# A change to a kernel

A Trainium2 kernel in Tile. Each change is traced through the code before it is run; then its result is given, and at the end why.

## The inputs

From the reference program:

~~~python
D_MODEL = 1024
BATCH = 1
SEQ = 256
DEPTH = 1
NSA_HEADS = 8
NSA_KV_GROUPS = 2
NSA_GROUP = NSA_HEADS // NSA_KV_GROUPS
NSA_HEAD_DIM = 64
ROPE_DIM = NSA_HEAD_DIM // 4
ROPE_THETA = 500000.0
CMP_BLOCK = 32
CMP_STRIDE = 16
CMP_HIDDEN = 256
SLC_BLOCK = 64
SLC_TOPK = 16
WINDOW = 512
Q_BLOCK = 128
RET_HEADS = 4
RET_QK_DIM = 128
RET_V_DIM = 256
RET_CHUNK = 128
RET_ROPE_THETA = 10000.0
D_FF = 2816
CONV_WIDTH = 3
EPS = 1e-6
NEG = -1e30
NSA_Q_W = NSA_HEADS * NSA_HEAD_DIM
NSA_KV_W = NSA_KV_GROUPS * NSA_HEAD_DIM
RET_QK_W = RET_HEADS * RET_QK_DIM
RET_V_W = RET_HEADS * RET_V_DIM
IN_SPLITS = (NSA_Q_W, 6 * NSA_KV_W, 3 * NSA_HEADS, RET_QK_W, RET_QK_W, RET_V_W, RET_V_W, 2 * D_MODEL)
IN_PROJ_W = sum(IN_SPLITS)
DEPTH_2 = 2
N_HEADS_A = 8
D_COMP_A = 32
D_V_A = 2 * D_COMP_A
WIDTH_A = N_HEADS_A * D_V_A
ROPE_DIMS = D_COMP_A // 4
WIDTH_B = 512
CONV_WIDTH_2 = 31
N_GROUPS_C = 4
GROUP_C = 128
WIDTH_C = N_GROUPS_C * GROUP_C
N_BRANCH = 3
def setup_inputs(seed=0):
    out = dict(first_inputs(seed))
    for name, value in second_inputs(seed + 1).items():
        if name != "x":
            out[name + "_2"] = value
    return out
def setup_inputs(seed=0):
    import zlib
    import numpy as np
    out = dict(_drawn_inputs(seed))
    spreads = {}
    factors = {'cmp_pe_k': 8.0,
     'cmp_pe_v': 8.0,
     'ret_gn_w': 6.322,
     'norm_ffn_w': 2.777,
     'ffn_conv_b': 4.691,
     'qnorm_g_2': 5.899,
     'knorm_g_2': 6.627,
     'lambda_q1_2': 8.0,
     'lambda_q2_2': 5.48,
     'subln_g_2': 6.386,
     'conv_b_2': 3.434,
     'conv_ln_g_2': 5.611,
     'conv_ln_b_2': 6.351,
     'b_gate_2': 8.0,
     'norm2_g_2': 3.185}
    for name, (base, spread) in spreads.items():
        noise = np.random.default_rng([zlib.crc32(name.encode()), seed]).standard_normal(out[name].shape)
        drawn = base * np.exp(spread * noise) if base else spread * noise
        out[name] = jnp.asarray(drawn.astype(out[name].dtype))
    for name, factor in factors.items():
        out[name] = (out[name] * factor).astype(out[name].dtype)
    return out
~~~

## The kernel

This version passes the check below. Parts that the changes do not touch are left out, as marked.

~~~python
import math
from contextlib import ExitStack
import numpy as np
import concourse.bass as bass
import concourse.tile as tile
from concourse import mybir
F32 = mybir.dt.float32
F32R = mybir.dt.float32r
BF16 = mybir.dt.bfloat16
AF = mybir.ActivationFunctionType
ALU = mybir.AluOpType
AX = mybir.AxisListType
S, D = 256, 1024
NT = S // 128
KD = D // 128
EPS = 1e-6
NEG = -1e30
FF = 2816
NF = FF // 128
LEAD_PAIRS = 2
CMP_AT = 9
WHOLE = 2
HEAD_ORDER = [g * 4 + p for p in range(4) for g in range(2)]
def _rows(w, k0, k1):
    return w[k0 * 128:k1 * 128].reshape(k1 - k0, 128, -1).transpose(1, 0, 2)
def _token_major(w, step=2):
    nk = w.shape[0] // 128
    return [(_rows(w, k, k + step).reshape(128, -1), 0) for k in range(0, nk, step)]
def _feature_major(w):
    nk, nf = w.shape[0] // 128, w.shape[1] // 128
    per = 8 // nk
    t = w.reshape(nk, 128, nf, 128).transpose(1, 2, 0, 3)
    return [(t[:, f:f + per].reshape(128, -1), 0) for f in range(0, nf, per)]
def _pairs(w, half):
    nk, nf = w.shape[0] // 128, half // 128
    t = w.reshape(nk, 128, 2, nf, 128).transpose(1, 3, 2, 0, 4)
    return [(t[:, f, g].reshape(128, -1), 0) for f in range(nf) for g in range(2)]
def _ffn_up(w):
    out = []
    for i in range(LEAD_PAIRS):
        out += _token_major(np.concatenate([w[:, g * FF + i * 128:g * FF + i * 128 + 128] for g in range(2)], 1), 4)
    return out + _pairs(w, FF)[2 * LEAD_PAIRS:]
WHOLES = {1024: 2, 0: 4}
def _whole(units, c):
    n = WHOLES.get(c, 0)
    return units[:len(units) - n] + [(t, WHOLE) for t, _ in units[len(units) - n:]]
# ... lines 47 to 58 left out
    lin = out + ret
# ... lines 60 to 84 left out
def _cols(v):
    return np.asarray(v).reshape(-1, 128).T
# ... lines 87 to 97 left out
    parts = {}
# ... lines 99 to 106 left out
    def tok(v):
        return v.reshape(2, 128, -1).transpose(1, 0, 2)
    def angles(inv):
        a = (t.astype(np.float32)[:, None] * inv[None].astype(np.float32)).astype(np.float64)
        return tok(np.cos(a)), tok(np.sin(a))
# ... lines 112 to 135 left out
def params(a):
    parts = {}
    def pe(v):
        return v.reshape(16, 128).T
# ... lines 140 to 144 left out
    for l in range(2):
# ... lines 146 to 149 left out
        parts[f"sg{l}"] = np.tile(a["subln_g_2"][l], 2)[:, None]
        parts[f"bg{l}"] = _cols(a["b_gate_2"][l])
    return _join(parts)
def row_vectors(a):
    big = [a["norm_mix_w"][0], a["norm_ffn_w"][0], a["norm_final_w"], a["norm1_g_2"][0], a["norm2_g_2"][0],
           a["norm1_g_2"][1], a["norm2_g_2"][1], a["ret_gn_w"][0].reshape(-1)]
    small = []
    for l in range(2):
        small += [a["qnorm_g_2"][l], a["knorm_g_2"][l], a["subln_g_2"][l],
                  a["lambda_q1_2"][l], a["lambda_q2_2"][l], a["lambda_k1_2"][l], a["lambda_k2_2"][l]]
    return np.concatenate(big + small).astype(np.float32)
class Metered:
    def __init__(self, engine, cost):
        self.engine, self.cost, self.spent = engine, cost, 0.0
    def __getattr__(self, name):
        f = getattr(self.engine, name)
        def call(out, *args, **kw):
            self.spent += self.cost(name, out, args)
            return f(out, *args, **kw)
        return call
def _width(ap):
    return math.prod(ap.shape[1:])
def vector_cost(name, out, args):
    return 0.065 + _width(args[0] if name == "tensor_reduce" else out) / 960
def tensor_cost(name, out, args):
    passes = 4 if args[0].dtype == F32 and name == "matmul" else 1
    return max(_width(out) * passes, 128) / 2400
class Engines:
    def __init__(self, nc):
        self.vector, self.tensor = Metered(nc.vector, vector_cost), Metered(nc.tensor, tensor_cost)
        self.scalar, self.gpsimd, self.sync = nc.scalar, nc.gpsimd, nc.sync
class Body:
    RING, STAGE = 8, 5
    START = 0
    def __init__(self, ctx, tc, units, coff, poff, x, wts, cst, prm, rows, out):
        self.ctx, self.tc, self.nc = ctx, tc, Engines(tc.nc)
        self.units, self.coff, self.poff = units, coff, poff
        self.xin, self.wts, self.cst, self.prm, self.rows, self.out = x, wts, cst, prm, rows, out
        self.n = 0
        self.bg = []
        self.pending = None
        self.norming = None
        self.offs = np.concatenate([[0], np.cumsum([128 * u[0] for u in units])])
        self.fetched = self.split_to = 0
        self.look = self.STAGE
        self.raws, self.open, self.lows, self.held = {}, [], [], []
        self.ready, self.taken = ([], []), ([], [])
    def nm(self, s):
        self.n += 1
        return f"{s}_{self.n}"
    def pool(self, name, bufs=1, psum=False, ctx=None):
        kw = dict(space=bass.MemoryType.PSUM) if psum else {}
        return (ctx or self.ctx).enter_context(
            self.tc.tile_pool(name=name, bufs=bufs, reuse_waits="tile", **kw))
    def t(self, pool, shape, tag, dt=F32, bufs=None):
        kw = {} if bufs is None else dict(bufs=bufs)
        return pool.tile(shape, dt, tag=tag, name=self.nm(tag), **kw)
    def stage(self):
        if len(self.open) >= self.STAGE:
            if not self.open[-self.STAGE][1]:
                self.low()
            assert self.open[-self.STAGE][1]
        e = [self.t(self.wp, [128, 1024], "stage", bufs=self.STAGE), False]
        self.open.append(e)
        return e
    def fetch(self):
        while (self.fetched < min(len(self.units), self.split_to + self.look)
# ... lines 217 to 220 left out
            w = self.units[i][0]
            self.nc.sync.dma_start(e[0][:, :w], bass.AP(tensor=self.wts.tensor,
                                                        offset=self.wts.offset + int(self.offs[i]), ap=[[w, 128], [1, w]]))
    def low(self):
        for hi, lo, e, w in self.lows:
            self.nc.vector.tensor_tensor(lo, e[0][:, :w], hi.bitcast(F32), op=ALU.subtract)
            e[1] = True
        self.lows = []
    def split(self):
        i = self.split_to
        n = len(self.held)
        if i == len(self.units):
            return False
        w, kind = self.units[i]
        if kind != WHOLE and n >= self.RING and not self.held[n - self.RING][2]:
            return False
        self.fetch()
        if i not in self.raws:
            return False
        e = self.raws.pop(i)
        self.split_to += 1
# ... lines 242 to 244 left out
        hi = self.t(self.wp, [128, 1024], "whi", F32R, bufs=self.RING)[:, :w]
        lo = self.t(self.wp, [128, 1024], "wlo", F32R, bufs=self.RING)[:, :w]
# ... lines 247 to 252 left out
    def advance(self):
        self.low()
        self.fetch()
        behind = sum(len(r) for r in self.ready) < 6 and self.norming is None
        for _ in range(2 if behind else 1):
            if not self.split():
                return
    def take(self, kind=0):
        while not self.ready[kind]:
            assert self.split()
            self.low()
        u = self.ready[kind].pop(0)
        if any(x[0] is u[0] for x in self.lows):
            self.low()
        self.taken[kind].append(u)
        return u[:2]
    def done(self, n=1, kind=0):
        for _ in range(n):
            u = self.taken[kind].pop(0)
            if u[1] is None:
                u[2][1] = True
            u[2] = True
    def tick(self):
        self.steps(0)
        self.advance()
        for prio in (1, 2, 3):
            self.steps(prio)
    def steps(self, prio):
        for g in [g for g in self.bg if g[3] == prio]:
            g[2] += g[1]
            while g[2] >= 1 and g in self.bg:
                g[2] -= 1
                if next(g[0], self) is self:
                    self.bg.remove(g)
    def spread(self, gen, rate=1.0, prio=2):
        g = [gen, rate, 0.0, prio]
        self.bg.append(g)
        return g
    def finish(self, *jobs):
        for g in jobs:
            if g in self.bg:
                for _ in g[0]:
                    pass
                self.bg.remove(g)
    def job(self, *fns, prio=0):
        def gen():
            for f in fns:
                if f:
                    f()
                yield
        return self.spread(gen(), prio=prio)
    def norm_step(self):
        if self.norming is not None and next(self.norming, self) is self:
            self.norming = None
    def ps(self, tag, dt=F32):
        return self.t(self.pp, [128, 512], tag, dt, bufs=self.psb[tag])
    def hi(self, hi, src, scale=None):
        self.nc.scalar.activation(hi, src, AF.Copy, **({} if scale is None else dict(scale=scale)))
    def lo(self, hi, lo, src, scale=None):
        nc = self.nc
        if scale is None:
            nc.vector.tensor_tensor(lo, src, hi.bitcast(F32), op=ALU.subtract)
        else:
            nc.vector.scalar_tensor_tensor(lo, src, scale, hi.bitcast(F32), op0=ALU.mult, op1=ALU.subtract)
    def mm3(self, out, lh, ll, rh, rl, start, stop):
        mm = self.nc.tensor.matmul
        mm(out, lh, rh, start=start, stop=False)
        mm(out, lh, rl, start=False, stop=False)
        mm(out, ll, rh, start=False, stop=stop)
    def rsqrt(self, out, ss, n, count):
        nc = self.nc
        nc.gpsimd.tensor_scalar(out, ss, 1.0 / count, EPS, op0=ALU.mult, op1=ALU.add)
        nc.gpsimd.tensor_tensor(out, out, self.mhalf[:, :n], op=ALU.pow)
    def col_bcast(self, i, pool=None, parts=1):
        t = self.t(pool or self.gp, [128, D], "gbc")
        n = D // parts
        for j in range(parts):
            self.nc.sync.dma_start(t[:, j * n:(j + 1) * n],
                                   bass.AP(tensor=self.rows.tensor, offset=self.rows.offset + i * D + j * n,
                                           ap=[[0, 128], [1, n]]))
            yield t
    def load_cols(self, pool, src, off, names, tag):
        a = off[names[0]][0]
        b = off[names[-1]][0] + off[names[-1]][1]
        t = self.t(pool, [128, b - a], tag)
        self.nc.sync.dma_start(t, src[:, a:b])
        return [t[:, off[n][0] - a:off[n][0] - a + off[n][1]] for n in names]
    def act_pair(self):
        return self.act("acth"), self.act("actl")
    def act(self, tag, dt=F32R):
        return self.t(self.ap_, [128, KD, S], tag, dt, bufs=2)
    def transpose4(self, src, hi, lo, tb, j0, n=4, scale=None, src0=None):
        p = self.ps("s")
        s0 = j0 if src0 is None else src0
        for j in range(n):
            self.nc.tensor.transpose(p[:, j * 128:(j + 1) * 128], src[:, (s0 + j) * 128:(s0 + j + 1) * 128], self.ident)
        d = (slice(None), slice(j0, j0 + n), slice(tb * 128, (tb + 1) * 128))
        pv = p[:, :n * 128].rearrange("p (j t) -> p j t", j=n)
        return lambda: self.hi(hi[d], pv, scale), lambda: self.lo(hi[d], lo[d], pv, scale), pv
    def norm_steps(self, g_fin=None, whole=False):
        nc = self.nc
        stt, act = nc.vector.scalar_tensor_tensor, nc.scalar.activation
        if whole:
            self.whole = self.act("acth", F32)
        acts = self.acts = self.act_pair()
        rest = []
        g, pend = self.next_gain, self.pending
        es, rs = [None] * NT, {}
        half = [slice(i * 512, (i + 1) * 512) for i in range(2)]
        def square(tb, i):
            if es[tb] is None:
                es[tb] = self.stage()
                rs[tb] = self.t(self.sm, [128, 4], "ss", bufs=4), self.t(self.sm, [128, 2], "rs", bufs=4)
            e, ss = es[tb][0][:, half[i]], rs[tb][0]
            xs = self.x[:, tb, half[i]]
            if g_fin is None:
                act(e, xs, AF.Square, scale=1.0 / 32, accum_out=ss[:, i:i + 1])
            else:
                nc.vector.tensor_tensor(e, xs, g_fin[:, half[i]], op=ALU.mult)
                act(pend[tb][i], xs, AF.Square, scale=1.0 / 32, accum_out=ss[:, i:i + 1])
                act(pend[tb][i], e, AF.Square, scale=1.0 / 32, accum_out=ss[:, 2 + i:3 + i])
        def add(tb, i):
            if pend:
                xs = self.x[:, tb, half[i]]
                nc.vector.tensor_tensor(xs, xs, pend[tb][i], op=ALU.add)
# ... lines 378 to 388 left out
        def scale(tb):
            for i in range(2):
                e = es[tb][0][:, half[i]]
                src, r = (self.x[:, tb, half[i]], 0) if g_fin is None else (e, 1)
                stt(e, src, rs[tb][1][:, r:r + 1], g[:, half[i]], op0=ALU.mult, op1=ALU.mult)
        def final(tb):
            if g_fin is not None:
                for i in range(2):
                    xs = self.x[:, tb, half[i]]
                    stt(xs, xs, rs[tb][1][:, 0:1], g_fin[:, half[i]], op0=ALU.mult, op1=ALU.mult)
        def turn(tb, i):
            *fs, p = self.transpose4(es[tb][0], *acts, tb, 4 * i)
            if whole:
                rest.append(lambda: act(self.whole[:, 4 * i:4 * i + 4, tb * 128:tb * 128 + 128], p, AF.Copy))
            return fs
        add(0, 0)
# ... lines 405 to 431 left out
        for _ in range(self.START):
# ... lines 433 to 441 left out
        es[1][1] = True
        for f in rest:
            f()
        for tb in range(NT):
# ... lines 446 to 450 left out
    def load_gain(self):
        i = next(self.gains, None)
        self.next_gain = None if i is None else next(self.col_bcast(i))
    def lin_tok(self, n, consume, lead=False, tag="lin"):
        hi, lo = self.acts
        p = [self.ps(tag) for _ in range(NT)]
        ws = {}
        def block(todo):
            for i, (tb, k) in enumerate(todo):
                u = k // 2
                if u not in ws:
                    ws[u] = [w if w is None else w[:, :2 * n].rearrange("p (k n) -> p k n", k=2) for w in self.take()]
                wh, wl = ws[u]
                s = slice(tb * 128, (tb + 1) * 128)
                if wl is None:
                    self.nc.tensor.matmul(p[tb][:, :n], self.whole[:, k, s], wh[:, k % 2], start=k == 0, stop=k == KD - 1)
                else:
                    self.mm3(p[tb][:, :n], hi[:, k, s], lo[:, k, s], wh[:, k % 2], wl[:, k % 2], k == 0, k == KD - 1)
                if k == KD - 1:
                    consume(tb, p[tb][:, :n])
                if lead and i == 1 and (tb, k) == (0, 5):
                    self.norm_step()
                if lead and (tb, k) == (1, 3) or not lead and (tb, k) in ((1, 1), (1, 3)):
                    self.done()
                if (tb, k) == (1, KD - 1):
                    self.done(3 if lead else 2)
            if lead and todo[-1] == (0, KD - 1):
                self.norm_step()
            self.tick()
        if lead:
            for tb in range(NT):
                for k in range(0, KD, 4):
                    block([(tb, k + i) for i in range(4)])
        else:
            for k in range(0, 4, 2):
                block([(tb, k + i) for tb in range(NT) for i in range(2)])
            for tb in range(NT):
                block([(tb, 4 + i) for i in range(4)])
    def lin_feat(self, acts, nk, groups, consume, start=0, tag="lin"):
        hi, lo = acts
        for g in range(start, groups):
            p = self.ps(tag).rearrange("p (f t) -> p f t", f=2)
            for f in range(2):
                if nk == KD or f == 0:
                    wh, wl = [w if w is None else w.rearrange("p (f k n) -> p f k n", k=nk, n=128) for w in self.take()]
                i = 0 if nk == KD else f
                for k in range(nk):
                    if wl is None:
                        self.nc.tensor.matmul(p[:, f], wh[:, i, k], self.whole[:, k], start=k == 0, stop=k == nk - 1)
                    else:
                        self.mm3(p[:, f], wh[:, i, k], wl[:, i, k], hi[:, k], lo[:, k], k == 0, k == nk - 1)
                if nk == KD or f == 1:
                    self.done()
                    if f == 1:
                        consume(g, p)
                    self.tick()
    def lin_res(self, acts, nk, g_fin=None, whole=False):
        hi, lo = acts
        final = self.next_gain is None
        cols = [[(0, 512), (512, 512)], [(0, 512), (512, 512)]]
        tags = [["lin", "lin"], ["o", "o"]]
        if final:
            cols[1][1:] = [(512, 256), (768, 256)]
            tags[1].append("s")
        p = [[self.ps(t) for t in ts] for ts in tags]
        body = nk - 4
        ws = {}
        def step(tb, kc, parts):
            if kc not in ws:
                ws[kc] = self.take()
            wh, wl = ws[kc]
            s = slice(tb * 128, (tb + 1) * 128)
            for i in parts:
                c, n = cols[tb][i]
                self.mm3(p[tb][i][:, :n], hi[:, kc, s], lo[:, kc, s], wh[:, c:c + n], wl[:, c:c + n], kc == 0, kc == nk - 1)
        def put(tb, i):
            c, n = cols[tb][i]
            xs = self.x[:, tb, c:c + n]
            self.nc.vector.tensor_tensor(xs, xs, p[tb][i][:, :n], op=ALU.add)
            self.nc.sync.dma_start(self.out[0, tb * 128:(tb + 1) * 128, c:c + n], xs)
        for kc in range(body):
            for tb in range(NT):
                step(tb, kc, range(len(cols[tb])))
            self.done()
            if kc == body - 3:
                self.look = 3
            self.tick()
        if final:
            for tb in range(NT):
                for i in range(len(cols[tb])):
                    for kc in range(body, nk):
                        step(tb, kc, (i,))
                    put(tb, i)
                    self.tick()
            return
        self.pending = p
        self.norming = self.norm_steps(g_fin, whole)
        for tb in range(NT):
            for h in range(2):
                for kc in range(body, nk):
                    step(tb, kc, (h,))
                    if (tb, h, kc) == (1, 1, body + 1):
                        self.norm_step()
                if (tb, h) == (1, 1):
                    self.done(4)
                self.norm_step()
                self.tick()
    def run(self):
        nc = self.nc
        self.psb = {"lin": 2, "s": 4, "o": 2}
        self.pp = self.pool("pp", psum=True)
        self.wp = self.pool("wp")
        self.ap_ = self.pool("ap")
        self.gp = self.pool("gp")
        self.sm = self.pool("sm")
# ... lines 566 to 568 left out
        def load_x(tb):
            for n in half:
                nc.sync.dma_start(self.x[:, tb, n], self.xin[0, tb * 128:(tb + 1) * 128, n])
# ... lines 572 to 591 left out
        for _ in range(3):
# ... lines 593 to 604 left out
        self.rv = self.t(cp, [128, 2, 256], "rv")
        nc.sync.dma_start(self.rv, bass.AP(tensor=self.rows.tensor, offset=self.rows.offset + 8 * D,
                                           ap=[[0, 128], [256, 2], [1, 256]]))
        self.START = 1
# ... lines 609 to 614 left out
        self.causb = self.t(cp, [128, 128], "causb", BF16)
        self.causb2 = self.causb[:, None, :].to_broadcast([128, 2, 128])
        self.mix1()
        self.ffn(conv=True)
        for l in range(2):
            self.mix2(l)
            self.ffn(conv=False, whole=l == 0)
    def small_values(self):
        copy = self.nc.vector.tensor_copy
        copy(self.identb, self.ident)
        copy(self.identr, self.ident)
        copy(self.causb, self.c["causal"])
        yield
        for l in range(2):
            yield from self.layer_values(l)
    def layer_values(self, l):
# ... lines 631 to 640 left out
        nc.vector.tensor_tensor(nlam, ls[:, 1:2], ls[:, 0:1], op=ALU.subtract)
        nc.vector.tensor_scalar(nlam, nlam, -lam_init, None, op0=ALU.add)
        nc.vector.tensor_scalar(rv[:, 0:32], rv[:, 0:32], 32 ** -0.5, None, op0=ALU.mult)
        nc.vector.tensor_tensor(rv[:, 8:32], rv[:, 8:32], rv[:, 40:64], op=ALU.mult)
        nc.vector.tensor_scalar(self.p[f"sg{l}"], self.p[f"sg{l}"], 1.0 - lam_init, None, op0=ALU.mult)
        nc.vector.tensor_scalar(hb, self.p[f"bg{l}"], 0.5, None, op0=ALU.mult)
        yield
    def ffn(self, conv, whole=True):
        nc = self.nc
        stt, act = nc.vector.scalar_tensor_tensor, nc.scalar.activation
        with ExitStack() as ctx:
            fp = self.pool("ffn", ctx=ctx)
            hidh = self.t(fp, [128, NF, S], "hidh", F32R)
            hidl = self.t(fp, [128, NF, S], "hidl", F32R)
            g_fin = None
            if conv:
                cw, cb = self.p["fcw"], self.p["fcb"]
                g_fin = next(self.col_bcast(2, fp))
            def consume(i, p):
                ys, sg = [], []
                def lead():
                    for f in range(2):
                        b = f * NF + i
                        y = self.t(fp, [128, S], "y", bufs=8)
                        act(y, p[:, f], AF.Identity, scale=cw[:, 3 * b + 2:3 * b + 3], bias=cb[:, b:b + 1])
                        ys.append(y)
                def taps():
                    for f in range(2):
                        b = f * NF + i
                        for d in (1, 2):
                            stt(ys[f][:, d:], p[:, f, :S - d], cw[:, 3 * b + 2 - d:3 * b + 3 - d], ys[f][:, d:],
                                op0=ALU.mult, op1=ALU.add)
                def silu():
                    sg.append(self.t(fp, [128, S], "sg", bufs=6))
                    act(sg[0], ys[0] if conv else p[:, 0], AF.Silu)
                def mult():
                    nc.vector.tensor_tensor(sg[0], sg[0], ys[1] if conv else p[:, 1], op=ALU.mult)
                self.job(*((lead, taps) if conv else ()), silu, mult, lambda: self.hi(hidh[:, i], sg[0]),
                         lambda: self.lo(hidh[:, i], hidl[:, i], sg[0]))
            self.lead_pairs(fp, consume)
            self.lin_feat(self.acts, KD, NF, consume, start=LEAD_PAIRS, tag="s")
            self.lin_res((hidh, hidl), NF, g_fin, whole)
    def lead_pairs(self, pool, consume):
        hi, lo = self.acts
        ws = []
        turned = [self.ps("s").rearrange("p (f t) -> p f t", f=2) for _ in range(LEAD_PAIRS)]
        for tb in range(NT):
            p = self.ps("lin")
            s = slice(tb * 128, (tb + 1) * 128)
            for i in range(LEAD_PAIRS):
                for k in range(KD):
                    if tb == 0 and k % 4 == 0:
                        ws.append([w.rearrange("p (k n) -> p k n", k=4) for w in self.take()])
                    wh, wl = ws[2 * i + k // 4]
                    self.mm3(p[:, i * 256:i * 256 + 256], hi[:, k, s], lo[:, k, s], wh[:, k % 4], wl[:, k % 4],
                             k == 0, k == KD - 1)
                    if tb == 0 and i == LEAD_PAIRS - 1 and k == 3:
                        self.norm_step()
                if tb == 1:
                    self.done(2)
                if i < LEAD_PAIRS - 1:
                    self.tick()
            def copy(tb=tb, p=p):
                ys = self.t(pool, [128, 512], "tm", bufs=2)
                self.nc.scalar.activation(ys, p, AF.Copy)
                tms.append(ys)
            def turn(tb=tb):
                for i in range(LEAD_PAIRS):
                    for f in range(2):
                        self.nc.tensor.transpose(turned[i][:, f, tb * 128:(tb + 1) * 128],
                                                 tms[tb][:, i * 256 + f * 128:i * 256 + f * 128 + 128], self.ident)
                    if tb == 1:
                        consume(i, turned[i])
            if tb == 0:
                tms = []
                self.norm_step()
            self.job(copy, None, turn)
            self.tick()
    def mix1(self):
        nc = self.nc
        tt, stt, act = nc.vector.tensor_tensor, nc.vector.scalar_tensor_tensor, nc.scalar.activation
        mm, tr = nc.tensor.matmul, nc.tensor.transpose
        c = self.c
        with ExitStack() as ctx:
            mp = self.pool("mix1", ctx=ctx)
            T = lambda shape, tag, dt=F32, bufs=1: self.t(mp, shape, tag, dt, bufs)
            pe, w2k, w2v = [self.p[n] for n in ("pe", "w2k", "w2v")]
            acts = self.acts
            rt = T([128, NT, 12, 64], "rt")
            cdup = T([128, NT, 4, 2, 64], "cdup")
            vsw = T([128, NT, 256], "vsw")
            gt = T([128, NT, 8, 3], "gt")
            sums = T([128, NT, 8, 3], "sums")
            def use_k(tb, p):
                def f():
                    act(rt[:, tb, 8:12], p[:, :256].rearrange("p (h d) -> p h d", d=64), AF.Copy)
                    act(cdup[:, tb], p[:, 256:].rearrange("p (h d) -> p h d", d=64)[:, :, None, :]
                        .to_broadcast([128, 4, 2, 64]), AF.Copy)
                self.job(f)
            def use_q(tb, p):
                self.job(lambda: act(rt[:, tb, :8], p.rearrange("p (h d) -> p h d", d=64), AF.Copy, scale=0.125))
            def use_v(tb, p):
                def f():
                    act(vsw[:, tb], p[:, :256], AF.Copy)
                    act(gt[:, tb], p[:, 256:].rearrange("p (h c) -> p h c", c=3), AF.Tanh, scale=0.5)
                self.job(f)
# ... lines 747 to 881 left out
            def compressed_turn(tb):
                p = self.ps("s")
                tr(p[:, :128], pcs[tb].rearrange("p h c -> p (h c)"), self.ident)
                act(pct[:, tb], p[:, :128], AF.Copy)
# ... lines 886 to 889 left out
            def scores(tb, hh):
                nk = 128 * (tb + 1)
                pi, gi = divmod(hh, 2)
                r = slice(gi * 64, gi * 64 + 64)
                p = prs[tb, hh] = self.ps("s")[:, :2 * nk].rearrange("p (k t) -> p k t", k=2)
                mm(p, qT[r, pi, tb * 128:(tb + 1) * 128], kT[r, :, :nk], start=True, stop=False)
                mm(p[:, :, nk - 128:], self.identb, self.causb2, start=False, stop=True)
# ... lines 897 to 973 left out
                def f(tb, p):
                    if not qkr:
                        qkr.append(T([128, 2, 4, S], "vr", bufs=2))
                    if tb == 0:
                        ys.append(T([128, NT, 4, 2, 64], "cdup"))
                    v = p.rearrange("p (h a d) -> p h a d", h=4, a=2)
                    y = ys[0][:, tb]
                    cb = rcos[:, tb, None, :].to_broadcast([128, 4, 64])
                    sb = rsin[:, tb, None, :].to_broadcast([128, 4, 64])
                    zs = []
                    def mults():
                        zs.append(T([128, 2, 4, 64], "rot"))
                        z = zs[0]
                        tt(y[:, :, 0], v[:, :, 0], cb, op=ALU.mult)
                        tt(z[:, 0], v[:, :, 1], sb, op=ALU.mult)
                        tt(y[:, :, 1], v[:, :, 0], sb, op=ALU.mult)
                        tt(z[:, 1], v[:, :, 1], cb, op=ALU.mult)
                        tt(y[:, :, 0], y[:, :, 0], z[:, 0], op=ALU.subtract)
                        tt(y[:, :, 1], y[:, :, 1], z[:, 1], op=ALU.add)
                    def turn():
                        q = self.ps("s")
                        for h in range(4):
                            tr(q[:, h * 128:(h + 1) * 128], y[:, h].rearrange("p a d -> p (a d)"), self.ident)
                        act(qkr[0][:, which, :, tb * 128:(tb + 1) * 128], q.rearrange("p (h t) -> p h t", h=4), AF.Copy)
                    jobs.append(self.job(mults, None, turn))
                return f
            def ret_scores():
                yield
                for h in range(4):
                    p = self.ps("s")
                    mm(p[:, :256], qkr[0][:, 1, h, :128], qkr[0][:, 0, h], start=True, stop=True)
                    mm(p[:, 256:384], qkr[0][:, 1, h, 128:], qkr[0][:, 0, h, 128:], start=True, stop=True)
                    tt(at[:, h], p[:, :384], decay[:, h], op=ALU.mult)
                    yield
            def ret_out():
                yield
                for h in range(4):
                    e = slice(h * 256, h * 256 + 256)
                    p = self.ps("s").rearrange("p (t e) -> p t e", t=2)
                    mm(p[:, 0], at[:, h, :128], vr[:, 0, e], start=True, stop=True)
                    mm(p[:, 1], at[:, h, 128:256], vr[:, 0, e], start=True, stop=False)
                    mm(p[:, 1], at[:, h, 256:], vr[:, 1, e], start=False, stop=True)
                    bs = T([128, 2, 6], "bs", bufs=2)
                    mv = T([128, 2, 2], "mv", bufs=2)
                    rr = T([128, 2, 2], "rr", bufs=2)
                    for tb in range(NT):
                        nc.vector.bn_stats(bs[:, tb], p[:, tb])
                        nc.vector.bn_aggr(mv[:, tb], bs[:, tb])
                    self.rsqrt(rr[:, 0], mv[:, :, 1], 2, 1.0)
                    stt(rr[:, 1], mv[:, :, 0], -1.0, rr[:, 0], op0=ALU.mult, op1=ALU.mult)
                    for tb in range(NT):
                        act(on[:, tb, e], p[:, tb], AF.Identity, scale=rr[:, 0, tb:tb + 1], bias=rr[:, 1, tb:tb + 1])
                    if h % 2:
                        e = slice(h // 2 * 512, h // 2 * 512 + 512)
                        for tb in range(NT):
                            tt(on[:, tb, e], on[:, tb, e], gn[:, e], op=ALU.mult)
                    yield
# ... lines 1031 to 1040 left out
            self.finish(job2)
            nsa = self.spread(attend(), 1.0, 0)
            self.lin_tok(512, use_qk(0), tag="s")
            self.lin_tok(512, use_qk(1), tag="s")
            at = T([128, 4, 384], "rt")
            self.finish(cmp_job)
            vr = T([128, NT, D], "vr", bufs=2)
            def use_vr(half):
                return lambda tb, p: self.job(lambda: act(vr[:, tb, half * 512:half * 512 + 512], p, AF.Copy))
            for half in range(2):
                self.lin_tok(512, use_vr(half))
                if half == 0:
                    self.finish(*jobs)
                    jobs.append(self.spread(ret_scores()))
            self.finish(*jobs)
            on = T([128, NT, D], "on")
            gn = self.next_gain
            job = self.spread(ret_out())
            orr = self.act_pair()
            jobs = []
            def use_g(half):
                def f(tb, p):
                    th, parts = [], []
                    o = on[:, tb, half * 512:half * 512 + 512]
                    def tanh():
                        if half == 0 and tb == 0:
                            self.finish(job)
                            self.load_gain()
                        th.append(T([128, 512], "prt", bufs=2))
                        act(th[0], p, AF.Tanh, scale=0.5)
                        stt(th[0], th[0], 1.0, p, op0=ALU.add, op1=ALU.mult)
                    def mult():
                        tt(o, o, th[0], op=ALU.mult)
                    def turn():
                        parts.extend(self.transpose4(on[:, tb], orr[0], orr[1], tb, half * 4, scale=0.5))
                        parts[0]()
                    jobs.append(self.job(tanh, mult, None, turn, lambda: parts[1]()))
                return f
            ga = []
            def use_gate(i, p):
                b, j = divmod(i, 4)
                if j == 0:
                    ga.append(T([128, KD, S], "vr", bufs=2))
                self.job(lambda: act(ga[b][:, 2 * j:2 * j + 2], p, AF.Tanh, scale=0.5))
            def use_b(j, p):
                v = ga[1][:, 2 * j:2 * j + 2]
                self.job(lambda: stt(v, v, 1.0, p, op0=ALU.add, op1=ALU.mult))
            def use_a(j, p):
                r = slice(2 * j, 2 * j + 2)
                v = ga[0][:, r]
                def f():
                    stt(v, v, 1.0, p, op0=ALU.add, op1=ALU.mult)
                    tt(v, v, ga[1][:, r], op=ALU.add)
                self.job(f, lambda: self.hi(mer[0][:, r], v, 0.5), lambda: self.lo(mer[0][:, r], mer[1][:, r], v, 0.5))
            self.lin_feat(acts, KD, 4, use_gate)
            for half in range(2):
                self.lin_tok(512, use_g(half))
            self.lin_feat(acts, KD, 8, use_gate, start=4, tag="s")
            self.finish(*jobs)
            self.lin_feat(orr, KD, 4, use_b)
            self.finish(nsa)
            mer = self.act_pair()
            self.lin_feat(oT, 4, 4, use_a, tag="s")
            self.lin_res(mer, KD)
    def mix2(self, l):
        nc = self.nc
        tt, stt, act = nc.vector.tensor_tensor, nc.vector.scalar_tensor_tensor, nc.scalar.activation
        mm, tr = nc.tensor.matmul, nc.tensor.transpose
        c = self.c
        with ExitStack() as ctx:
            mp = self.pool(f"mix2{l}", ctx=ctx)
            T = lambda shape, tag, dt=F32, bufs=1: self.t(mp, shape, tag, dt, bufs)
            cw, cb, lg, lb = [self.p[f"{n}{l}"] for n in ("cw", "cb", "lg", "lb")]
            hb, nlam = self.half[l]
            rv = self.rv[:, l]
            dft_s = c["dft_s"].rearrange("p (t n) -> p t n", t=2)
            dft_g = c["dft_g"].rearrange("p (t n) -> p t n", t=2)
            avg = self.avg
            acts = self.acts
            halves = lambda t: (t[:, :4], t[:, 4:])
            slot = [halves(self.act("actl"))]
            gl = [T([128, S + 30], f"gl{b}") for b in range(4)]
            for b in range(4):
                nc.gpsimd.memset(gl[b][:, :15], 0.0)
                nc.gpsimd.memset(gl[b][:, S + 15:], 0.0)
            cv = T([128, 4, S], "cv")
            cwv = cw.rearrange("p (b w) -> p b w", b=4)
            glued = []
            def use_glu(i, p):
                th = []
                def tanh():
                    th.append(T([128, S], "gth"))
                    act(th[0], p[:, 1], AF.Tanh, scale=0.5)
                def mult():
                    stt(gl[i][:, 15:15 + S], th[0], 1.0, p[:, 0], op0=ALU.add, op1=ALU.mult)
                    glued.append(i)
                self.job(tanh, mult)
            pace = {"conv": 3.0, "free": False, "last": False}
            def convolve():
                credit = 0.0
                v, t = nc.vector, nc.tensor
                mark = v.spent, t.spent
                for b0 in (0, 2):
                    while b0 + 1 not in glued:
                        yield
                    for j in range(31):
                        for b in (b0, b0 + 1):
                            while credit < 0.4 and not pace["last"]:
                                mark = v.spent, t.spent
                                yield
                                credit += (t.spent - mark[1]) * pace["conv"] - (v.spent - mark[0])
                            credit -= 0.4
                            src = gl[b][:, j:j + S]
                            if j == 0:
                                nc.vector.tensor_scalar(cv[:, b], src, cwv[:, b, 0:1], None, op0=ALU.mult)
                            else:
                                stt(cv[:, b], src, cwv[:, b, j:j + 1], cv[:, b], op0=ALU.mult, op1=ALU.add)
                    for b in (b0, b0 + 1):
# ... lines 1159 to 1163 left out
            def conv_norm():
                zh, zl = slot[0]
                pm = self.ps("s")[:, :S]
                for b in range(4):
                    mm(pm, avg, cv[:, b], start=b == 0, stop=b == 3)
                tt(cv, cv, pm[:, None, :].to_broadcast([128, 4, S]), op=ALU.subtract)
                yield
                sq = T([128, 4, S], "xf")
# ... lines 1172 to 1174 left out
                for tb in range(NT):
                    for b in range(4):
                        mm(pv[:, tb:tb + 1], sq[:, b, tb * 128:(tb + 1) * 128], avg[:, :1], start=b == 0, stop=b == 3)
                rs = T([128, 2], "rsc")
                nc.vector.tensor_copy(rs, pv[:, :2])
# ... lines 1180 to 1202 left out
                def f(tb, p):
                    pv = p.rearrange("p (h k d) -> p h k d", h=8, k=2)
                    qn = qk[which][:, :, tb]
                    ss = T([128, 8, 2], "ss16", bufs=3)
                    sq = T([128, 8, 2, 32], "pr", bufs=2)
                    def square():
                        act(sq, pv, AF.Square)
                        act(qn, pv, AF.Copy)
                    def root():
                        nc.vector.tensor_reduce(ss, sq, axis=AX.X, op=ALU.add)
                        ssf = ss.rearrange("p h k -> p (h k)")
                        self.rsqrt(ssf, ssf, 16, 32)
                    def scale():
                        tt(qn, qn, ss[:, :, :, None].to_broadcast([128, 8, 2, 32]), op=ALU.mult)
                        g = qn[:, :, :, :n]
                        tt(g, g, gain[:, None, None, :].to_broadcast([128, 8, 2, n]), op=ALU.mult)
                    def rope():
                        rt = T([128, 8, 2, 8], "rot")
                        r8, r1, r2 = qn[:, :, :, 0:8], qn[:, :, :, 0:4], qn[:, :, :, 4:8]
                        tt(rt[:, :, :, :4], r2, sinv[:, tb, None, None, :4].to_broadcast([128, 8, 2, 4]), op=ALU.mult)
                        tt(rt[:, :, :, 4:], r1, sinv[:, tb, None, None, 4:].to_broadcast([128, 8, 2, 4]), op=ALU.mult)
                        tt(r8, r8, cosv[:, tb, None, None, :].to_broadcast([128, 8, 2, 8]), op=ALU.mult)
                        tt(r8, r8, rt, op=ALU.add)
                    jobs.append(self.job(square, root, None, scale, rope))
                return f
            stacks, turned, probs, weights, outs = {}, {}, {}, {}, {}
            def stack(h):
                for w in range(2):
                    v = qk[w][:, h].rearrange("p t k d -> p (t k) d")
                    st = stacks[h, w] = T([128, 4, 3, 32], "qs", F32R, bufs=2)
                    hi2 = st[:, :, 0:2] if w == 0 else st[:, :, 0:3:2]
                    act(hi2, v[:, :, None, :].to_broadcast([128, 4, 2, 32]), AF.Copy)
                    tt(st[:, :, 2 - w], v, st[:, :, 0].bitcast(F32), op=ALU.subtract)
# ... lines 1236 to 1262 left out
                def f():
                    for tb in range(NT):
                        for k in range(2):
                            act(pr[:, tb, k], ps[tb][:, k], AF.Exp, bias=nm[:, tb, k:k + 1],
                                accum_out=sm[:, tb, hs, k:k + 1])
# ... lines 1268 to 1275 left out
                def f():
                    for tb in range(NT):
                        stt(pr[:, tb, 0], pr[:, tb, 1], nl[:, tb:tb + 1], pr[:, tb, 0], op0=ALU.mult, op1=ALU.add)
# ... lines 1279 to 1352 left out
            def fourier():
                frh, frl = slot[0]
                us, ws = {}, {}
                f = None
                for i in range(7):
                    g = i - 2
                    if 0 <= g < 4:
                        if g % 2 == 0:
                            f = T([128, 2, S], "mg")
                        w = ws.pop(g)
                        tt(f[:, g % 2, 1:128], w[:, 1:128], w[:, 129:], op=ALU.subtract)
                        tt(f[:, g % 2, 255:128:-1], w[:, 1:128], w[:, 129:], op=ALU.add)
                        nc.vector.tensor_copy(f[:, g % 2, 0:129:128], w[:, 0:129:128])
                    g = i - 1
                    if 0 <= g < 4:
                        p = self.ps("o")
                        u = us.pop(g)
                        mm(p[:, :129], dft_g[:, 0], u[:, :129], start=True, stop=True)
                        mm(p[:, 129:256], dft_g[:, 1], u[:, 129:], start=True, stop=True)
                        ws[g] = T([128, S], "u", bufs=2)
                        act(ws[g], p[:, :S], AF.Copy)
                    if i < 4:
                        p = self.ps("o")[:, :S]
                        for tb in range(NT):
                            mm(p, xf[:, tb, i * 128:(i + 1) * 128], dft_s[:, tb], start=tb == 0, stop=tb == 1)
                        us[i] = T([128, S], "u", bufs=2)
                        act(us[i], p, AF.Copy)
                    yield
                    g = i - 2
                    if g in (1, 3):
                        r = slice(g - 1, g + 1)
                        self.hi(frh[:, r], f)
                        yield
                        self.lo(frh[:, r], frl[:, r], f)
            tg = {}
            def use_gate(i):
                def f(j, p):
                    if i == 1:
                        if j % 2 == 0:
                            tg["b"] = T([128, 4, S], ("qn", "kn")[j // 2])
                        g = tg["b"][:, 2 * (j % 2):2 * (j % 2) + 2]
                    else:
                        g = T([128, 2, S], "tg", bufs=4)
                    tg[i, j] = g
                    def tanh():
                        for f in range(2):
                            n = i * 8 + 2 * j + f
                            act(g[:, f], p[:, f], AF.Tanh, scale=0.5, bias=hb[:, n:n + 1])
                    self.job(tanh)
                return f
            def use_y(i):
                def f(j, p):
                    r = slice(2 * j, 2 * j + 2)
                    m, g = mg[:, r], tg[i, j]
                    def mult():
                        stt(m if i == 2 else g, g, 1.0, p, op0=ALU.add, op1=ALU.mult)
                        if i != 2:
                            tt(m, m, g, op=ALU.add)
                    self.job(mult, *([lambda: self.hi(mer[0][:, r], m, 0.5),
                                      lambda: self.lo(mer[0][:, r], mer[1][:, r], m, 0.5)] if i == 1 else []))
                return f
            conv = self.spread(convolve(), prio=3)
            pace["conv"] = 0.97
            self.lin_tok(512, use_qk(0), lead=True)
            self.lin_feat(acts, KD, 4, use_glu, tag="s")
            self.lin_tok(512, use_qk(1))
            xf = T([128, NT, 512], "xf")
            self.lin_tok(512, lambda tb, p: self.job(lambda: act(xf[:, tb], p, AF.Copy)))
            pace["conv"] = 1.0
            self.finish(*jobs)
            att = self.spread(attend(), 0.95, 0)
            v2 = T([128, NT, 512], "v2")
            four = self.spread(fourier(), 0.9, 3)
            self.lin_tok(512, lambda tb, p: self.job(lambda: act(v2[:, tb], p, AF.Copy)))
            self.lin_feat(acts, KD, 4, use_gate(2))
            slot.append(halves(self.act("acth")))
            self.finish(four)
            mg = T([128, KD, S], "mg")
            self.lin_feat(slot[0], 4, 4, use_y(2))
            pace["free"] = True
            pace["conv"] = 1.0
            self.lin_feat(acts, KD, 4, use_gate(0))
            self.lin_feat(acts, KD, 4, use_gate(1))
            self.finish(att)
            self.lin_feat(slot[1], 4, 4, use_y(0))
            pace["last"] = True
            self.finish(conv)
            mer = self.act_pair()
            self.lin_feat(slot[0], 4, 4, use_y(1), tag="s")
            self.lin_res(mer, KD)
def kernel(**inputs):
    import concourse.bacc as bacc
    from concourse.bass_utils import run_bass_kernel_spmd
    a = {n: np.asarray(v) for n, v in inputs.items()}
    parts = weight_units(a)
    coff, cst = constants()
    poff, prm = params(a)
    arrays = {
        "in_x": np.ascontiguousarray(a["x"]),
        "in_wts": np.concatenate([np.ascontiguousarray(c).reshape(-1) for c, _ in parts]),
        "in_cst": cst,
        "in_prm": prm,
        "in_rows": row_vectors(a),
    }
    nc = bacc.Bacc("TRN2", target_bir_lowering=False, num_devices=1)
    args = [nc.dram_tensor(n, v.shape, mybir.dt.from_np(v.dtype), kind="ExternalInput").ap() for n, v in arrays.items()]
    out = nc.dram_tensor("out_0_dram", (1, S, D), F32, kind="ExternalOutput").ap()
    with tile.TileContext(nc) as tc:
        with ExitStack() as ctx:
            ctx.enter_context(tc.manual_schedule())
            Body(ctx, tc, [(c.shape[1], f) for c, f in parts], coff, poff, *args, out).run()
    return run_bass_kernel_spmd(nc, [arrays], core_ids=[0]).results[0]["out_0_dram"]
~~~

## The check

Each version is built for the chip and then run in the instruction-level simulator with its race detector on. The run must end, and the outputs must be finite and agree with the reference within bounds. A version can fail by a data race, a semaphore race, a deadlock, NaN or inf, wrong values, a read of memory that it has not written, or a refusal by the build. The simulator fills memory that was never written with NaN and refuses most reads of bytes that still belong to an earlier tile. Tile gives a tile its slot at its first write; tiles of one tag take their slots in the order in which the code first writes them, while other ready work may be reordered; a deadlock over slots is found when the kernel is built. The race detector takes semaphore waits and drains, with what follows from them, as order. Queue order serves between TensorE's matmuls and transposes, except in the row-tile case below; on another engine it does not order a compute instruction's write after an earlier compute instruction's read, whatever the distance. It also counts as data races, when nothing orders them, two engines on one PSUM bank and 32-partition quadrant, reads included; two matmuls from different row tiles of one tiling mode into one bank and quadrant; and two Pool instructions in which different Q7 cores both read or both write the same 16 partitions, the cores being counted from each operand's start partition. A wait on an engine's compute instruction covers its earlier compute instructions. Most reads of SBUF or PSUM bytes last written under another tensor's name are refused, padding included.

## Change 1, to the kernel above

~~~diff
--- before.py
+++ after.py
@@ -178,6 +178,26 @@
     def __init__(self, nc):
         self.vector, self.tensor = Metered(nc.vector, vector_cost), Metered(nc.tensor, tensor_cost)
         self.scalar, self.gpsimd, self.sync = nc.scalar, nc.gpsimd, nc.sync
+class Part:
+    def __init__(self, tiles, part):
+        self.tiles, self.part = tiles, part
+    def __getitem__(self, at):
+        p, k, *rest = at
+        if isinstance(k, slice):
+            i, k = k.start // 4, slice(k.start % 4, k.start % 4 + k.stop - k.start)
+        else:
+            i, k = divmod(k, 4)
+        return self.tiles[i][(p, self.part, k, *rest)]
+class Act:
+    def __init__(self, tiles):
+        self.tiles = tiles
+        self.parts = Part(tiles, 0), Part(tiles, 1)
+    def __iter__(self):
+        return iter(self.parts)
+    def __getitem__(self, i):
+        return self.parts[i]
+    def both(self, k):
+        return self.tiles[k // 4][:, :, k % 4]
 class Body:
     RING, STAGE = 8, 5
     START = 0
@@ -337,10 +357,8 @@
         t = self.t(pool, [128, b - a], tag)
         self.nc.sync.dma_start(t, src[:, a:b])
         return [t[:, off[n][0] - a:off[n][0] - a + off[n][1]] for n in names]
-    def act_pair(self):
-        return self.act("acth"), self.act("actl")
-    def act(self, tag, dt=F32R):
-        return self.t(self.ap_, [128, KD, S], tag, dt, bufs=2)
+    def act(self, n=KD):
+        return Act([self.t(self.ap_, [128, 2, 4, S], "act", F32R, bufs=4) for _ in range(n // 4)])
     def transpose4(self, src, hi, lo, tb, j0, n=4, scale=None, src0=None):
         p = self.ps("s")
         s0 = j0 if src0 is None else src0
@@ -353,8 +371,8 @@
         nc = self.nc
         stt, act = nc.vector.scalar_tensor_tensor, nc.scalar.activation
         if whole:
-            self.whole = self.act("acth", F32)
-        acts = self.acts = self.act_pair()
+            self.whole = self.t(self.ap_, [128, KD, S], "act", bufs=4)
+        acts = self.acts = self.act()
         rest = []
         g, pend = self.next_gain, self.pending
         es, rs = [None] * NT, {}
@@ -504,6 +522,22 @@
                     if f == 1:
                         consume(g, p)
                     self.tick()
+    def lin_joint(self, acts, groups, consume, start=0):
+        hi = acts[0]
+        mm = self.nc.tensor.matmul
+        for g in range(start, groups):
+            ps = []
+            for f in range(2):
+                p = self.ps("lin" if g % 3 == 2 else "s").rearrange("p (a t) -> p a t", a=2)
+                ps.append(p)
+                wh, wl = [w.rearrange("p (k n) -> p k n", k=KD) for w in self.take()]
+                for k in range(KD):
+                    mm(p, wh[:, k], acts.both(k), start=k == 0, stop=False)
+                    mm(p[:, 0], wl[:, k], hi[:, k], start=False, stop=k == KD - 1)
+                self.done()
+                if f == 1:
+                    consume(g, ps)
+                self.tick()
     def lin_res(self, acts, nk, g_fin=None, whole=False):
         hi, lo = acts
         final = self.next_gain is None
@@ -656,6 +690,21 @@
             if conv:
                 cw, cb = self.p["fcw"], self.p["fcb"]
                 g_fin = next(self.col_bcast(2, fp))
+            def consume_joint(i, ps):
+                sg = [self.t(fp, [128, 2, S], "y2", bufs=4)]
+                def copy():
+                    for f in range(2):
+                        act(sg[0][:, f], ps[f][:, 1], AF.Copy)
+                def sums():
+                    for f in range(2):
+                        nc.vector.tensor_tensor(sg[0][:, f], ps[f][:, 0], sg[0][:, f], op=ALU.add)
+                def silu():
+                    sg.append(self.t(fp, [128, S], "sg", bufs=6))
+                    act(sg[1], sg[0][:, 0], AF.Silu)
+                def mult():
+                    nc.vector.tensor_tensor(sg[1], sg[1], sg[0][:, 1], op=ALU.mult)
+                self.job(copy, sums, silu, mult, lambda: self.hi(hidh[:, i], sg[1]),
+                         lambda: self.lo(hidh[:, i], hidl[:, i], sg[1]))
             def consume(i, p):
                 ys, sg = [], []
                 def lead():
@@ -678,7 +727,10 @@
                 self.job(*((lead, taps) if conv else ()), silu, mult, lambda: self.hi(hidh[:, i], sg[0]),
                          lambda: self.lo(hidh[:, i], hidl[:, i], sg[0]))
             self.lead_pairs(fp, consume)
-            self.lin_feat(self.acts, KD, NF, consume, start=LEAD_PAIRS, tag="s")
+            if conv:
+                self.lin_feat(self.acts, KD, NF, consume, start=LEAD_PAIRS, tag="s")
+            else:
+                self.lin_joint(self.acts, NF, consume_joint, start=LEAD_PAIRS)
             self.lin_res((hidh, hidl), NF, g_fin, whole)
     def lead_pairs(self, pool, consume):
         hi, lo = self.acts
@@ -1056,7 +1108,7 @@
             on = T([128, NT, D], "on")
             gn = self.next_gain
             job = self.spread(ret_out())
-            orr = self.act_pair()
+            orr = self.act()
             jobs = []
             def use_g(half):
                 def f(tb, p):
@@ -1099,7 +1151,7 @@
             self.finish(*jobs)
             self.lin_feat(orr, KD, 4, use_b)
             self.finish(nsa)
-            mer = self.act_pair()
+            mer = self.act()
             self.lin_feat(oT, 4, 4, use_a, tag="s")
             self.lin_res(mer, KD)
     def mix2(self, l):
@@ -1117,8 +1169,7 @@
             dft_g = c["dft_g"].rearrange("p (t n) -> p t n", t=2)
             avg = self.avg
             acts = self.acts
-            halves = lambda t: (t[:, :4], t[:, 4:])
-            slot = [halves(self.act("actl"))]
+            slot = [self.act(4)]
             gl = [T([128, S + 30], f"gl{b}") for b in range(4)]
             for b in range(4):
                 nc.gpsimd.memset(gl[b][:, :15], 0.0)
@@ -1425,7 +1476,7 @@
             four = self.spread(fourier(), 0.9, 3)
             self.lin_tok(512, lambda tb, p: self.job(lambda: act(v2[:, tb], p, AF.Copy)))
             self.lin_feat(acts, KD, 4, use_gate(2))
-            slot.append(halves(self.act("acth")))
+            slot.append(self.act(4))
             self.finish(four)
             mg = T([128, KD, S], "mg")
             self.lin_feat(slot[0], 4, 4, use_y(2))
@@ -1437,7 +1488,7 @@
             self.lin_feat(slot[1], 4, 4, use_y(0))
             pace["last"] = True
             self.finish(conv)
-            mer = self.act_pair()
+            mer = self.act()
             self.lin_feat(slot[0], 4, 4, use_y(1), tag="s")
             self.lin_res(mer, KD)
 def kernel(**inputs):
~~~

### Trace

1. The hunks, in the diff's order.
 - New classes `Part` and `Act` are index adapters over tiles of shape `[128, 2, 4, S]`.
 - `act_pair` and the old `act` go. Tags `acth` and `actl` (2 bufs each) become one tag `act`, bufs=4.
 - `norm_steps`: `self.whole` becomes an F32 tile of tag `act`, and `acts` an `Act` of two tiles.
 - `lin_joint` is new: PSUM tags `lin` and `s`, two tiles per pair, 512-column matmuls.
 - `consume_joint` is new: tag `y2`, `[128, 2, S]`, bufs=4, plus `sg`.
 - `ffn`: the `conv=False` calls use `lin_joint`.
 - `orr`, `mer` (twice) and `slot[0]`, `slot[1]` move to `Act`; the slots have one tile each.

2. Space. A tile `[128, 2, 4, 256]` takes 2*4*256*4 = 8192 bytes per partition, as `[128, 8, 256]` did. Four slots take 32 KiB against 2*2*8 KiB = 32 KiB before. In the `conv=False` FFN, `y2` adds 4*2048 = 8 KiB, but `y` (8*1024) is only created under `conv`, as is the FFN pool's gain column. That FFN therefore stays below the `conv=True` one, so space closes.

3. Indexing. Does every printed use land in the right tile?
 - `transpose4` uses `slice(j0, j0 + n)` with j0 = 0 or 4. For 4 it gives i = 1, k = 0:4, so the view is `tiles[1][:, part, 0:4, tb]`.
 - `hi[:, k, s]` with k = 7 gives divmod (1, 3).
 - `mer[0][:, r]` with r = 2j:2j+2: j=1 gives tile 0, 2:4; j=2 gives tile 1, 0:2; j=3 gives tile 1, 2:4. No slice straddles tiles.
 - `frh[:, r]` in `fourier` has r = 0:2 and 2:4 in a one-tile `Act`.
 - `hi, lo = acts` and `*acts` go through `__iter__` and give two parts.
 Uses in the left-out parts of `conv_norm` and in the attention's turn cannot be checked. A slice of a `Part` there would need a start; nothing is asserted about those lines.

4. Slots of tag `act`, in order of first write. The first norm writes A0 (2 tiles), then `orr` (2): four live. `mer` of `mix1` is first written in `use_a` jobs. The last reads of A0 are in `self.lin_feat(acts, KD, 8, use_gate, start=4, tag="s")`, emitted before, so two slots are free. The next norm's A1 is written while `mer` is read. `orr` was last read in `use_b`, so two more are free.

5. Norm with `whole=True`. `self.whole` is requested before `acts`, but its writes sit in `rest`, run after `es[1][1] = True`; the turns write the two acts tiles earlier. Three slots are needed. Both A1 (read last in the FFN's up projection) and `mer` are finished by then, so four are free.

6. `mix2`. Live are A2 (2) and `whole` (1). `slot[0]` takes the fourth. Can `slot[1]` get a slot while A2 is still read by `use_gate(0)` and `use_gate(1)`? Only the one of `whole`. Were slots a strict ring, the next after A2a, A2b, `whole`, `slot[0]` would be A2a's. ACT could then stall before the tanh jobs that free the gates' PSUM. Tile takes slots from a free pool, however, so the slot of the finished `whole` serves. The old tags also left only `whole`'s `acth` slot for `slot[1]`, since A2's hi half held the other. The requirement that `whole` be read out first is therefore unchanged, and this does not add a cycle.

7. `mer` of `mix2` is first written in `use_y(1)` jobs. A2 ended with `use_gate(1)`, `slot[1]` with `use_y(0)`; only `slot[0]` is live. Two are free for `mer`, and a third when A3 begins; `slot[0]` ends with the `use_y(1)` matmuls, which come before `lin_res`. A3's two tiles fit.

8. Weights in `lin_joint`. `_pairs` makes `t[:, f, g]` of shape [128, nk, 128], width 1024, so `"p (k n) -> p k n", k=KD` gives k-major blocks of 128 columns. Units run f by f with g = 0, 1 inside, matching one take per half. LEAD_PAIRS*2 units are replaced by the token-major ones, and `start=LEAD_PAIRS` skips them. A None in `wl` would break the rearrange, but `_ffn_up` builds its units with `_token_major` and `_pairs`, which mark them 0, not `WHOLE`.

9. Arithmetic. `mm(p, wh[:, k], acts.both(k), ...)` has moving shape [128, 2, 256] = 512 columns and output 512 fp32 = one bank. It puts wh·hi in `p[:, 0]` and wh·lo in `p[:, 1]`. The second matmul adds wl·hi to `p[:, 0]`. At k=0 the first sets start, clearing the bank's bits and writing every column; all later ones accumulate. Each half has its own bank, so f=1's start does not clear f=0. `p[:, 1]` never gets stop=True from a matmul that writes it; the Trainium skill's PSUM page says the last-matmul flag has no observable effect on hardware. `sums` adds `ps[f][:, 0]` to the copy of `[:, 1]`: the same three products as `mm3`.

10. PSUM reads. ACT copies `ps[f][:, 1]`, and VectorE reads `ps[f][:, 0]` with `sg[0][:, f]` as second operand. Could the two meet in one bank? The add needs the copy's output of that f, so it waits for it; the other f is another bank. Only one input of the add lies in PSUM, which is what the PSUM page allows VectorE. Both SBUF outputs are legal.

11. PSUM slots. g=2 takes two `lin`; the lead tiles `p` of tb 0 and 1 are the previous holders. Their `copy` steps are emitted by the last tick of `lead_pairs`. `turned` holds two of four `s`.
 - g=2, f=0: tb=1's job runs None. f=1: it runs `turn`, which queues both consumes; pair 2 runs `copy`.
 - g=3, f=0 takes the third `s`; the tick runs both `silu`s and pair 2's `sums`. f=1 takes the fourth; the tick runs both `mult`s, so `turned` ends.
 - g=4 takes the slots of `turned`; g=5 `lin`, g=6 the slots of g=3.
 Each pair's `sums` is emitted one tick after its `copy`, so reuse three pairs later never meets an unemitted reader.
 - The last: g=20 `lin`, g=21 `s`. `sums` of 20 falls in g=21's first tick, before `lin_res` writes its `lin` tiles. In the final call the extra `s` tile takes g=19's, long finished.

12. Jobs and SBUF rings. `y2` lives from `copy` to `mult`, four ticks, so two or three pairs live against 4 bufs. `sg` lives four ticks against 6. Job 21 writes `hidl[:, 21]` at the tick of kc=4 of `lin_res`; kc=21 is emitted after the body of 18. So hid is written, under its own name, before each read.

13. Metering and takes. `tensor_cost` sees `args[0]` = `wh[:, k]` in F32R, passes 1. `self.done()` once per `take()` keeps `taken` in step, as the KD case of `lin_feat` did. The ticks per pair remain two.

14. Weighing. No printed step ends in a fault. The riskiest new access is the first write of `slot[1]` under a four-slot tag; it closes on the free pool and `whole` being read out. `both(k)` closes on the norm writing both parts before `lead_pairs` reads them. The remaining risk is how left-out lines index a `Part`. The forecast is that the check is passed.

Verdict before the run: it passes the check (chance of passing: 83 in 100).

### Result

The version passed the check.

## Why change 1 passed

A near version was refused by the build:

~~~text
AssertionError: Matmult output 0 (lin_275_1190): the access pattern [[512, 128], [0, 2], [1, 256]] ([step, count] pairs, steps in elements) names some elements more than once. No semaphore wait can go between two writes of one instruction, and bass does not define which of them stays (an accumulating DMA loses additions). Name each element once, or split the instruction into several, each waiting for the one before to complete.
  line 640, in run: self.mix1()
  line 1118, in mix1: self.lin_feat(acts, KD, 4, use_gate)
  line 522, in lin_feat: mm(p[:, f, None].to_broadcast([128, 2, S]), wh[:, i, k], acts.both(k), start=False, stop=k == nk - 1)
  line 168, in call: return f(out, *args, **kw)
~~~

From that version to this one (the hunks that bear on the fault; one other is left out):

~~~diff
--- before.py
+++ after.py
@@ -517,8 +516,4 @@
                     if wl is None:
                         self.nc.tensor.matmul(p[:, f], wh[:, i, k], self.whole[:, k], start=k == 0, stop=k == nk - 1)
-                    elif joint:
-                        mm = self.nc.tensor.matmul
-                        mm(p[:, f], wl[:, i, k], hi[:, k], start=k == 0, stop=False)
-                        mm(p[:, f, None].to_broadcast([128, 2, S]), wh[:, i, k], acts.both(k), start=False, stop=k == nk - 1)
                     else:
                         self.mm3(p[:, f], wh[:, i, k], wl[:, i, k], hi[:, k], lo[:, k], k == 0, k == nk - 1)
@@ -528,4 +523,20 @@
                         consume(g, p)
                     self.tick()
+    def lin_joint(self, acts, groups, consume, start=0):
+        hi = acts[0]
+        mm = self.nc.tensor.matmul
+        for g in range(start, groups):
+            ps = []
+            for f in range(2):
+                p = self.ps("lin" if g % 3 == 2 else "s").rearrange("p (a t) -> p a t", a=2)
+                ps.append(p)
+                wh, wl = [w.rearrange("p (k n) -> p k n", k=KD) for w in self.take()]
+                for k in range(KD):
+                    mm(p, wh[:, k], acts.both(k), start=k == 0, stop=False)
+                    mm(p[:, 0], wl[:, k], hi[:, k], start=False, stop=k == KD - 1)
+                self.done()
+                if f == 1:
+                    consume(g, ps)
+                self.tick()
     def lin_res(self, acts, nk, g_fin=None, whole=False):
         hi, lo = acts
@@ -680,4 +691,19 @@
                 cw, cb = self.p["fcw"], self.p["fcb"]
                 g_fin = next(self.col_bcast(2, fp))
+            def consume_joint(i, ps):
+                sg = [self.t(fp, [128, 2, S], "y2", bufs=4)]
+                def copy():
+                    for f in range(2):
+                        act(sg[0][:, f], ps[f][:, 1], AF.Copy)
+                def sums():
+                    for f in range(2):
+                        nc.vector.tensor_tensor(sg[0][:, f], ps[f][:, 0], sg[0][:, f], op=ALU.add)
+                def silu():
+                    sg.append(self.t(fp, [128, S], "sg", bufs=6))
+                    act(sg[1], sg[0][:, 0], AF.Silu)
+                def mult():
+                    nc.vector.tensor_tensor(sg[1], sg[1], sg[0][:, 1], op=ALU.mult)
+                self.job(copy, sums, silu, mult, lambda: self.hi(hidh[:, i], sg[1]),
+                         lambda: self.lo(hidh[:, i], hidl[:, i], sg[1]))
             def consume(i, p):
                 ys, sg = [], []
@@ -702,5 +728,8 @@
                          lambda: self.lo(hidh[:, i], hidl[:, i], sg[0]))
             self.lead_pairs(fp, consume)
-            self.lin_feat(self.acts, KD, NF, consume, start=LEAD_PAIRS, tag="s")
+            if conv:
+                self.lin_feat(self.acts, KD, NF, consume, start=LEAD_PAIRS, tag="s")
+            else:
+                self.lin_joint(self.acts, NF, consume_joint, start=LEAD_PAIRS)
             self.lin_res((hidh, hidl), NF, g_fin, whole)
     def lead_pairs(self, pool, consume):
~~~

The easiest break is the joint product of one weight block with both halves of the activation. `mm(p, wh[:, k], acts.both(k), start=k == 0, stop=False)` streams 2 x 256 = 512 columns, so its output must name 512 distinct places. The line that provides them is `p = self.ps("lin" if g % 3 == 2 else "s").rearrange("p (a t) -> p a t", a=2)`: one whole 512-column bank per half f, wh·hi in `p[:, 0]`, wh·lo in `p[:, 1]`. `sums` then adds the two outside the PE.

The near version kept both halves f in one bank and folded the products with `p[:, f, None].to_broadcast([128, 2, S])`. Its message shows the output pattern `[[512, 128], [0, 2], [1, 256]]`: a step of 0 with count 2, so each of the 256 columns is named twice by one instruction. The rule comes from the message: an output may name each element once. The changed `lin_feat` drops that branch, and `lin_joint` has no broadcast output.

Accumulation also holds. The k=0 start writes all 512 columns of its own bank, so later matmuls add, as the Trainium skill's PSUM page describes for a group led by `first_mm`. `sums` has one PSUM input.

On a chip. No chip run of this version is shown, and a pass in the simulator leaves that open.

The trace in hindsight. The forecast was right. Step 9 decided it, with step 10 for the readers: 512 distinct columns, one bank per f, same three products.

Step 12 holds in "`sg` lives four ticks against 6": `sg` is created in `silu` and last read by the low-part lambda, so it is in use in four ticks; at two ticks a pair the 6 bufs suffice.

The pass settles, for the simulator, the doubt of step 3 about left-out users of `Part`, and the slot order of steps 6 and 11. Step 5 rested on the partly printed `norm_steps`, step 6 on a free pool rather than a strict ring.

To carry over. When one matmul is widened to stream two operands at once, check that its output pattern names as many distinct PSUM elements as it streams columns and fits one bank, and that the partial sums are added afterwards by a later instruction.
